# A change to a kernel

A Trainium2 kernel in Tile for eight cores. Each change is traced through the code before it is run; then its result is given, and at the end why.

## The inputs

From the reference program:

~~~python
D_MODEL = 2048
BATCH = 1
SEQ = 1024
DEPTH = 1
D_MIX = D_MODEL
RWKV_W = D_MIX // 2
HGRN_W = D_MIX - RWKV_W
RWKV_HEAD = 64
RWKV_HEADS = RWKV_W // RWKV_HEAD
HGRN_EXPAND = 128
HGRN_HEADS = HGRN_W // HGRN_EXPAND
HGRN_DV = HGRN_W // HGRN_HEADS
DECAY_LORA = 96
A_LORA = 96
CHUNK = 64
NORM_EPS = 1e-6
LNX_EPS = 64e-5
N_RWKV_COLS = 4 * RWKV_W + DECAY_LORA + A_LORA
N_HGRN_COLS = 4 * HGRN_W
N_IN = N_RWKV_COLS + N_HGRN_COLS
kernel_name = "hymba_rwkv7_hgrn2_layer"
_first_inputs = setup_float32
_narrow_inputs = setup_float32
_drawn_inputs = setup_float32
def setup_float32(seed: int = 0) -> dict:
    key = jax.random.key(0)
    ks = jax.random.split(key, 20)
    f32 = jnp.float32
    nrm = lambda k, s, sc: (jax.random.normal(k, s, f32) * sc)
    return {
        "x": nrm(ks[0], (BATCH, SEQ, D_MODEL), 1.0),
        "norm_g": 1.0 + nrm(ks[1], (DEPTH, D_MODEL), 0.02),
        "w_in": nrm(ks[2], (DEPTH, D_MODEL, N_IN), D_MODEL ** -0.5),
        "mu": jax.random.uniform(ks[3], (DEPTH, N_RWKV_COLS), f32, 0.0, 1.0),
        "w0": jax.random.uniform(ks[4], (DEPTH, RWKV_W), f32, -4.0, 0.0),
        "w2": nrm(ks[5], (DEPTH, DECAY_LORA, RWKV_W), 0.1),
        "a0": nrm(ks[6], (DEPTH, RWKV_W), 0.1),
        "a2": nrm(ks[7], (DEPTH, A_LORA, RWKV_W), 0.1),
        "k_k": 0.85 + nrm(ks[8], (DEPTH, RWKV_W), 0.02),
        "k_a": 1.0 + nrm(ks[9], (DEPTH, RWKV_W), 0.02),
        "r_k": nrm(ks[10], (DEPTH, RWKV_HEADS, RWKV_HEAD), 0.1),
        "lnx_w": 1.0 + nrm(ks[11], (DEPTH, RWKV_W), 0.02),
        "lnx_b": nrm(ks[12], (DEPTH, RWKV_W), 0.01),
        "hgrn_norm_g": 1.0 + nrm(ks[13], (DEPTH, HGRN_W), 0.02),
        "lb_param": nrm(ks[14], (DEPTH + 1, HGRN_W), 0.1),
        "w_out": nrm(ks[15], (DEPTH, D_MIX, D_MODEL), D_MIX ** -0.5),
        "final_g": 1.0 + nrm(ks[16], (D_MODEL,), 0.02),
    }
def setup_float32(seed=0):
    import zlib
    import numpy as np
    out = dict(_first_inputs(seed))
    spreads = {}
    factors = {'a0': 4.554,
     'k_k': 8.0,
     'k_a': 8.0,
     'lnx_w': 8.0,
     'lnx_b': 8.0,
     'hgrn_norm_g': 7.459,
     'final_g': 2.899}
    for name, (base, spread) in spreads.items():
        noise = np.random.default_rng([zlib.crc32(name.encode()), seed]).standard_normal(out[name].shape)
        drawn = base * np.exp(spread * noise) if base else spread * noise
        out[name] = __import__('jax').numpy.asarray(drawn.astype(out[name].dtype))
    for name, factor in factors.items():
        out[name] = (out[name] * factor).astype(out[name].dtype)
    return out
def setup_float32(seed=0):
    out = dict(_narrow_inputs(seed))
    wider = {'k_k': 11.39,
     'k_a': 3.76,
     'lnx_w': 5.09,
     'lnx_b': 10.34,
     'hgrn_norm_g': 4.25,
     'final_g': 3.26}
    for name, times in wider.items():
        mean = out[name].mean()
        out[name] = (mean + times * (out[name] - mean)).astype(out[name].dtype)
    return out
def setup_float32(seed=0):
    import zlib
    import numpy as np
    out = dict(_drawn_inputs(seed))
    spreads = {}
    factors = {}
    for name, (base, spread) in spreads.items():
        noise = np.random.default_rng([zlib.crc32(name.encode()), seed]).standard_normal(out[name].shape)
        drawn = base * np.exp(spread * noise) if base else spread * noise
        out[name] = __import__('jax').numpy.asarray(drawn.astype(out[name].dtype))
    for name, factor in factors.items():
        out[name] = (out[name] * factor).astype(out[name].dtype)
    return out
def setup_inputs():
    return {k: jnp.asarray(v).astype(jnp.bfloat16) for k, v in setup_float32(0).items()}
~~~

## The kernel

This version passes the check below.

~~~python
from contextlib import ExitStack
from concourse import mybir
import concourse.bass as bass
from concourse.libnrt import (
    PhysicalAddress,
    get_dma_mask_from_physical,
    logical_to_physical_core_id,
)
from concourse.kernels.custom_comms.mesh import (
    tile_mesh_allgather_device,
    tile_mesh_alltoall_device,
)
F32 = mybir.dt.float32
BF = mybir.dt.bfloat16
AF = mybir.ActivationFunctionType
OP = mybir.AluOpType
RG = [list(range(8))]
ALL = ("core_a", "core_b", "hbm")
RK_COLS = 4096 + 192
NORM_EPS = 1e-6
LNX_EPS = 64e-5
C_W = 0.6065306597126334
def input_shard_spec():
    return {
        "w0": (None, ALL),
        "w2": (None, None, ALL),
        "a0": (None, ALL),
        "a2": (None, None, ALL),
        "k_k": (None, ALL),
        "k_a": (None, ALL),
        "r_k": (None, ALL, None),
        "lnx_w": (None, ALL),
        "lnx_b": (None, ALL),
        "hgrn_norm_g": (None, ALL),
        "lb_param": (None, ALL),
        "w_out": (None, None, ALL),
        "final_g": (ALL,),
    }
def kernel(tc, ins, outs):
    nc = tc.nc
    V, A, G, T, S = nc.vector, nc.scalar, nc.gpsimd, nc.tensor, nc.sync
    A.preload_act_table_set("exp_and_others")
    pid = nc.partition_id()
    x, w_in, out = ins["x"], ins["w_in"], outs[0]
    NS = mybir.DependencyInfo(mybir.DependencyClass.NoSync, mybir.DependencyReason.SCHED_ONLY)
    SY = mybir.DependencyInfo(mybir.DependencyClass.Sync, mybir.DependencyReason.DATA)
    with ExitStack() as es:
        cp = es.enter_context(tc.sbuf_pool(name="const", bufs=1))
        pp = es.enter_context(tc.psum_pool(name="psum", bufs=1))
        def C(shape, dt, name):
            return cp.tile(shape, dt, name=name)
        def H(shape, dt, name, bufs=1, tag=None):
            return hp.tile(shape, dt, name=name, tag=tag or name, bufs=bufs)
        def P(shape, dt, name, tag):
            return pp.tile(shape, dt, name=name, tag=tag, bufs=2)
        yr0 = C([128, 8192], BF, "yr0")
        wo = C([128, 16, 256], BF, "wo")
        xres = C([128, 8, 256], BF, "xres")
        fg = C([128, 256], BF, "fg")
        def flat(t):
            return t[:].rearrange("p a b -> p (a b)")
        wl = flat(wo).rearrange("p (k c) -> p k c", k=16)
        w_lo = w_in[0, :, 4096:4352].rearrange("(k p) c -> p k c", p=128)
        ngr = C([16, 128], BF, "ngr")
        mlr = C([2, 128], BF, "mlr")
        V.memset(mlr[:], 0.0)
        xs = yr0[:, 0:2048]
        for c in range(2):
            cs = slice(1024 * c, 1024 * c + 1024)
            xl_i = S.dma_start(
                out=xs[0:64, cs],
                in_=x[0, 0:512, cs].rearrange("(g r) d -> g r d", g=2)[:, bass.ds(pid * 32, 32), :],
            )
            A.dma_start(out=xs[64:128, cs], in_=x[0, bass.ds(pid * 64 + 512, 64), cs])
        A.dma_start(out=mlr[:, 0:96], in_=ins["mu"][0, 4096:4288].rearrange("(j c) -> j c", c=96))
        ws = [C([128, 16, 128], BF, f"ws{j}") for j in range(8)]
        w_v = w_in[0].rearrange("(k p) c -> p k c", p=128)
        def load_w(j, eng=S):
            base = j * 1024 if j < 4 else RK_COLS + (j - 4) * 1024
            return eng.dma_start(out=ws[j][:], in_=w_v[:, :, bass.ds(pid * 128 + base, 128)])
        wl_i = S.dma_start(out=wl, in_=w_lo)
        tc.add_manual_dep(wl_i.ins, xl_i.ins.name, NS, reason="the tokens first")
        ws1_i = load_w(1)
        tc.add_manual_dep(ws1_i.ins, wl_i.ins.name, NS, reason="in order")
        prow = C([32, 128], BF, "prow")
        V.memset(prow[:], 0.0)
        mu = ins["mu"][0, :]
        A.dma_start(out=prow[0:4, :], in_=mu[0:4096].rearrange("(j c) -> j c", c=1024)[:, bass.ds(pid * 128, 128)])
        ploads = [(prow[i : i + 1, :], ins[n][:, :]) for i, n in ((6, "w0"), (7, "a0"), (8, "k_k"), (9, "k_a"), (11, "lnx_w"), (12, "lnx_b"), (13, "hgrn_norm_g"))]
        ploads.append((prow[10:11, :], ins["r_k"].rearrange("a b c -> a (b c)")))
        ploads.append((prow[14:16, :], ins["lb_param"][:, :]))
        w2s = C([96, 128], BF, "w2s")
        a2s = C([96, 128], BF, "a2s")
        ploads += [(w2s[:], ins["w2"][0]), (a2s[:], ins["a2"][0])]
        def sel(ap, pattern, base, cm, op=OP.is_ge, fill=0.0):
            return G.affine_select(ap, ap, pattern, op, fill, base=base, channel_multiplier=cm)
        def grp(ap, g, lo, hi):
            ng = 128 // g
            n = ap.shape[1] // ng
            sel(ap, [[-g, ng], [0, n]], -lo, 1)
            return sel(ap, [[g, ng], [0, n]], hi - 1, -1)
        ident = C([128, 128], BF, "ident")
        G.memset(ident[:], 0.0)
        sel(ident[:], [[-1, 128]], 0, 1, OP.not_equal, 1.0)
        identb = ident[:].unsqueeze(1)
        G.dma_start(out=ngr[:], in_=ins["norm_g"][0, :].rearrange("(k p) -> k p", p=128))
        for d_, s_ in ploads[0:5]:
            G.dma_start(out=d_, in_=s_)
        on128 = C([128, 128], BF, "on128")
        V.memset(on128[:], 1.0 / 128)
        mbd = C([128, 4, 128], BF, "mbd")
        V.memset(mbd[:], 0.0)
        wup = P([128, 512], F32, "wup", "proj")
        for i_ in range(17):
            T.matmul(wup[:], lhsT=mbd[:, 0, :], rhs=flat(mbd) if i_ < 8 else xs[:, 0:512], start=True, stop=True)
        nhalf = C([128, 1], F32, "nhalf")
        V.memset(nhalf[:], -0.5)
        cb = C([128, 4], F32, "cb")
        for i_, v_ in enumerate((5.545177444479562, LNX_EPS, NORM_EPS, 40.0)):
            V.memset(cb[:, i_ : i_ + 1], v_)
        sq = yr0[:, 2048:4096]
        ssq = C([128, 5], F32, "ssq")
        for c in range(2):
            lo = 1024 * c
            A.activation(sq[:, lo : lo + 544], xs[:, lo : lo + 544], AF.Square, accum_out=ssq[:, 2 * c : 2 * c + 1])
            V.scalar_tensor_tensor(
                sq[:, lo + 544 : lo + 1024], xs[:, lo + 544 : lo + 1024], 1.0, xs[:, lo + 544 : lo + 1024],
                OP.mult, OP.mult, accum_out=ssq[:, 2 * c + 1 : 2 * c + 2],
            )
        for d_, s_ in ploads[5:]:
            ld = S.dma_start(out=d_, in_=s_)
            tc.add_manual_dep(ld.ins, ws1_i.ins.name, NS, reason="in order")
        V.reduce_sum(ssq[:, 4:5], ssq[:, 0:4], axis=mybir.AxisListType.X)
        V.tensor_scalar(ssq[:, 4:5], ssq[:, 4:5], 1.0 / 2048, NORM_EPS, OP.mult, OP.add)
        rs0 = C([128, 1], F32, "rs0")
        G.tensor_tensor(rs0[:], ssq[:, 4:5], nhalf[:, 0:1], OP.pow)
        par = C([128, 34], F32, "par")
        ppg = P([128, 16], BF, "ppg", "rg")
        T.transpose(ppg[:], ngr[:], ident[0:16, 0:16])
        V.tensor_copy(par[:, 16:32], ppg[:])
        drs = C([128, 128], BF, "drs")
        V.tensor_scalar(drs[:], ident[:], rs0[:, 0:1], None, OP.mult)
        hn = flat(xres)
        hnq = hn.rearrange("p (q k j) -> p q k j", q=4, k=16)
        hn0 = hnq[:, 0:2]
        pts = []
        for kq in range(4):
            pt = P([128, 4, 128], F32, "pt", "inv" if kq % 2 else "hg")
            pts.append(pt)
            for k in range(4):
                pt_i = T.matmul(pt[:, k, :], lhsT=xs[:, 128 * (4 * kq + k) : 128 * (4 * kq + k) + 128], rhs=drs[:], start=True, stop=True)
            ng = par[:, 16 + 4 * kq : 20 + 4 * kq]
            if kq == 1:
                for k in range(4):
                    A.activation(
                        hn0[:, :, 4 + k, :], pt[:, k, 0:64].rearrange("p (g j) -> p g j", g=2), AF.Copy, scale=ng[:, k : k + 1],
                    )
                continue
            hn_i = V.tensor_tensor(
                hn0[:, :, 4 * kq : 4 * kq + 4, :].rearrange("p g k j -> p k g j"),
                pt[:, :, 0:64].rearrange("p k (g j) -> p k g j", g=2),
                ng.unsqueeze(2).unsqueeze(3).to_broadcast([128, 4, 2, 32]), OP.mult,
            )
        for kq in range(4):
            if kq == 3:
                for k in range(4):
                    A.activation(
                        hnq[:, 2:4, 12 + k, :], pts[3][:, k, 64:128].rearrange("p (g j) -> p g j", g=2), AF.Copy, scale=par[:, 28 + k : 29 + k],
                    )
                continue
            i_ = V.tensor_tensor(
                hnq[:, 2:4, 4 * kq : 4 * kq + 4, :].rearrange("p g k j -> p k g j"),
                pts[kq][:, :, 64:128].rearrange("p k (g j) -> p k g j", g=2),
                par[:, 16 + 4 * kq : 20 + 4 * kq].unsqueeze(2).unsqueeze(3).to_broadcast([128, 4, 2, 32]), OP.mult,
            )
            tc.add_manual_dep(i_.ins, hn_i.ins.name, NS, reason="the first half goes first")
            hn1_i = i_
        hna_t = [cp.tile([128, 8256], BF, name=f"hna{h}") for h in range(2)]
        hna0 = hna_t[0][:, 0:8192].rearrange("p (g r k j) -> p g r k j", g=2, r=8, k=16)
        hna1 = hna_t[1][:, 0:8192].rearrange("p (r g k j) -> p r g k j", r=8, g=2, k=16)
        def gather(dst, src, stream):
            tile_mesh_allgather_device(tc, dst, src, "R P F -> S P R F", replica_groups=RG, stream=stream)
        for g in range(2):
            gather(hna0[:, g].rearrange("p r k j -> p r (k j)"), hn0[:, g].rearrange("p k j -> p (k j)"), g)
        pml = P([128, 2], BF, "pml", "proj")
        pml_i = T.transpose(pml[:], mlr[:], ident[0:2, 0:2])
        tc.add_manual_dep(pml_i.ins, pt_i.ins.name, NS, reason="the tokens first")
        i_ = V.tensor_copy(par[:, 32:34], pml[:])
        tc.add_manual_dep(i_.ins, hn_i.ins.name, NS, reason="the tokens first")
        lor = C([96, 2, 131], BF, "lor")
        lraw = C([96, 2, 131], BF, "lraw")
        lmx = C([96, 2, 131], BF, "lmx")
        V.memset(lraw[:], 0.0)
        for ty in range(2):
            pl = P([128, 128], F32, "pl", "rg")
            for q in (slice(0, 2), slice(2, 4)) if ty == 0 else (slice(0, 4),):
                for k in range(16):
                    T.matmul(
                        pl[0:96, 32 * q.start : 32 * q.stop].rearrange("p (g j) -> p g j", j=32),
                        lhsT=wl[:, k, 96 * ty : 96 * ty + 96], rhs=hnq[:, q, k, :], start=k == 0, stop=k == 15,
                    )
            mul = par[0:96, 32 + ty : 33 + ty]
            w = lraw[:, ty, :]
            A.activation(w[:, 0:66].rearrange("p (g j) -> p g j", g=2)[:, :, 1:33], pl[0:96, 0:64].rearrange("p (g j) -> p g j", g=2), AF.Copy)
            V.tensor_copy(w[:, 67:131], pl[0:96, 64:128])
            d = (lor if ty else lmx)[:, ty, 1:131]
            V.tensor_tensor(d, w[:, 0:130], w[:, 1:131], OP.subtract)
            V.scalar_tensor_tensor(d, d, mul, w[:, 1:131], OP.mult, OP.add)
            V.tensor_scalar(lor[:, ty, 0:34:33], w[:, 32:66:33], mul, None, OP.mult)
            lor_i = V.tensor_scalar(lor[:, ty, 66:67], w[:, 130:131], mul, None, OP.mult)
            if ty == 0:
                V.tensor_copy(lor[:, 0, 1:68:33], d[:, 0:67:33])
                A.activation(lor[:, 0, 2:68].rearrange("p (g j) -> p g j", g=2)[:, :, 0:31], d[:, 1:67].rearrange("p (g j) -> p g j", g=2)[:, :, 0:31], AF.Tanh)
                A.activation(lor[:, 0, 68:131], d[:, 67:130], AF.Tanh)
        lora = yr0[0:96, 4096:6192].rearrange("p (r a t) -> p r a t", r=8, a=2)
        gather(lora.rearrange("p r a t -> p r (a t)"), lor[:].rearrange("p a t -> p (a t)"), 2)
        ppar = P([128, 32], BF, "ppar", "rg")
        T.transpose(ppar[:], prow[:], ident[0:32, 0:32])
        V.tensor_copy(par[:, 0:16], ppar[:, 0:16])
        der = C([128, 16], F32, "der")
        V.tensor_scalar(der[:, 0:4], par[:, 0:4], -1.0, 1.0, OP.mult, OP.add)
        V.tensor_scalar(der[:, 4:6], par[:, 6:8], 0.5, None, OP.mult)
        V.tensor_scalar(der[:, 6:7], par[:, 9:10], 0.5, None, OP.mult)
        V.tensor_scalar(der[:, 7:8], par[:, 9:10], -0.5, 1.0, OP.mult, OP.add)
        V.tensor_tensor(der[:, 11:12], par[:, 14:15], par[:, 15:16], OP.subtract)
        phase_a = []
        phase_a.append(A.activation(der[:, 12:13], der[:, 11:12], AF.Tanh, scale=0.5))
        V.tensor_scalar(der[:, 13:14], der[:, 12:13], -0.5, 0.5, OP.mult, OP.add)
        V.tensor_scalar(der[:, 14:15], der[:, 12:13], 0.5, 0.5 + 2.4e-7, OP.mult, OP.add)
        def full(name, v, dt=BF):
            t = C([128, 128], dt, name)
            i_ = G.memset(t[:], v)
            tc.add_manual_dep(i_.ins, lor_i.ins.name, SY, reason="the gathers go first")
            return t
        bd1 = full("bd1", 1.0)
        sel(bd1[:], [[-64, 2], [0, 64]], 0, 1)
        sel(bd1[:], [[64, 2], [0, 64]], 63, -1)
        m_lt = full("m_lt", 1.0)
        sel(m_lt[:], [[1, 128]], -1, -1)
        m_tt1 = full("m_tt1", 0.0)
        G.memset(m_tt1[:].rearrange("p (g j) -> p g j", j=2)[:, :, 1], 1.0)
        grp(m_tt1[:], 2, 0, 1)
        sel(m_tt1[:], [[-1, 128]], 0, 1, OP.not_equal, 1.0)
        LEVELS = (2, 4, 8, 16, 32, 64)
        m_p, p1b = {}, {}
        for m in LEVELS:
            m_p[m] = C([128, 64], BF, f"m_p{m}")
            i_ = G.memset(m_p[m][:], 1.0)
            tc.add_manual_dep(i_.ins, lor_i.ins.name, SY, reason="the gathers go first")
            grp(m_p[m][:], 2 * m, m, 2 * m)
            sel(m_p[m][:], [[-2 * m, 64 // m], [-1, m]], 0, 1, OP.not_equal, 1.0)
            p1b[m] = C([128, 8, 128], BF, f"p1_{m}")
            i_ = V.tensor_copy(p1b[m][:], identb.to_broadcast([128, 8, 128]))
            tc.add_manual_dep(i_.ins, lor_i.ins.name, NS, reason="the norm goes first")
        bd64 = C([128, 128], BF, "bd64")
        V.tensor_scalar(bd64[:], bd1[:], 1.0 / 64, None, OP.mult)
        cen = C([128, 128], BF, "cen")
        V.tensor_tensor(cen[:], ident[:], bd64[:], OP.subtract)
        zer = C([128, 128], BF, "zer")
        V.memset(zer[:], 0.0)
        scm1 = C([128, 4, 129], BF, "scm1")
        V.memset(scm1[:], 1.0)
        V.memset(scm1[:, :, 0:1], 0.0)
        scm2 = C([128, 4, 128], BF, "scm2")
        V.memset(scm2[:], 1.0)
        V.memset(scm2[:, :, 0:1], 0.0)
        nbd = C([128, 4, 128], F32, "nbd")
        V.memset(nbd[:], 0.0)
        for j in (0, 2, 5, 6, 4, 3, 7):
            ld = load_w(j)
            tc.add_manual_dep(ld.ins, lor_i.ins.name, SY, reason="the gathers go first")
        hn1_go = G.tensor_copy(hn[0:1, 1024:1025], hn[0:1, 1024:1025])
        tc.add_manual_dep(hn1_go.ins, ld.ins.name, SY, reason="the sections go first")
        gather(hna_t[1][:, 0:8192].rearrange("p (r f) -> p r f", r=8), hn[:, 1024:2048], 3)
        scr = C([1, 1], BF, "scr")
        hn1_in = G.tensor_copy(scr[:], hna_t[1][0:1, 0:1])
        m_h = {}
        for m in (8, 4):
            m_h[m] = C([128, 128], BF, f"m_h{m}")
            ms = G.memset(m_h[m][:], 0.0)
            if m == 8:
                tc.add_manual_dep(ms.ins, lor_i.ins.name, SY, reason="the gathers go first")
            else:
                tc.add_manual_dep(ms.ins, mask_i.ins.name, NS, reason="in order")
            G.memset(m_h[m][:].rearrange("p (g j) -> p g j", j=2 * m)[:, :, m : 2 * m], 1.0)
            mask_i = grp(m_h[m][:], 2 * m, 0, m)
        m_d4 = C([128, 128], BF, "m_d4")
        ms = G.memset(m_d4[:], 1.0)
        tc.add_manual_dep(ms.ins, mask_i.ins.name, NS, reason="in order")
        grp(m_d4[:], 4, 0, 4)
        sel(m_d4[:], [[1, 128]], 0, -1)
        def pc(i):
            return par[:, i : i + 1]
        def dc(i):
            return der[:, i : i + 1]
        def firsts(r0, r1, a0, a1, e0, e1):
            return lora[:, r0:r1, a0:a1, 1 + 33 * e0 : 2 + 33 * (e1 - 1) : 33]
        def lasts(r0, r1, e0, e1):
            return lora[:, r0:r1, :, 33 * e0 : 1 + 33 * (e1 - 1) : 33]
        V.tensor_tensor(firsts(1, 8, 0, 2, 0, 3), firsts(1, 8, 0, 2, 0, 3), lasts(0, 7, 0, 3), OP.add)
        V.tensor_tensor(firsts(0, 1, 0, 2, 1, 3), firsts(0, 1, 0, 2, 1, 3), lasts(7, 8, 0, 2), OP.add)
        A.activation(firsts(0, 8, 0, 1, 0, 3), firsts(0, 8, 0, 1, 0, 3), AF.Tanh)
        lw_h = [C([128, 4, 129], F32, f"lw{h}") for h in range(2)]
        ta_h = [C([128, 512], BF, f"ta{h}") for h in range(2)]
        lw_aff = []
        pw_mm = []
        for h in range(2):
            pw = P([128, 512], F32, "pw", "inv" if h else "hg")
            pa = P([128, 512], F32, "pa", "inv" if h else "hg")
            for ps, w_, ty in ((pw, w2s, 0), (pa, a2s, 1)):
                for g in range(2 - h):
                    lo, n_ = (67, 64) if h else (1 + 33 * g, 32)
                    mm_i = T.matmul(ps[:, 256 * g : 256 * g + 8 * n_], lhsT=w_[:], rhs=lora[:, :, ty, lo : lo + n_], start=True, stop=True)
                    pw_mm.append(mm_i)
            V.memset(lw_h[h][:, :, 0:1], 0.0)
            lwv = lw_h[h][:, :, 1:129]
            phase_a.append(A.activation(lwv, pw[:].rearrange("p (b t) -> p b t", b=4), AF.Tanh, scale=0.5, bias=dc(4)))
            lw_aff.append(V.tensor_scalar(lwv, lwv, 0.5, 0.5, OP.mult, OP.add))
            phase_a.append(A.activation(ta_h[h][:], pa[:], AF.Tanh, scale=0.5, bias=dc(5)))
        pre6 = A.preload_act_table_set("natural_log_exp_and_others")
        for a_ in phase_a:
            tc.add_manual_dep(pre6.ins, a_.ins.name, NS, reason="act table order")
        exps = []
        def act(*a, **k):
            i_ = A.activation(*a, **k)
            if a[2] in (AF.Exp, AF.Ln):
                exps.append(i_)
                tc.add_manual_dep(i_.ins, pre6.ins.name, NS, reason="act table order")
            return i_
        hp = es.enter_context(tc.sbuf_pool(name="half", bufs=1, reuse_waits="tile"))
        late = [
            (wo[:], ins["w_out"][0].rearrange("(k p) c -> p k c", p=128)),
            (xres[:], x[0].rearrange("(n t) d -> t n d", t=128)[:, :, bass.ds(pid * 256, 256)]),
            (fg[:], ins["final_g"][:].unsqueeze(0).to_broadcast([128, 256])),
        ]
        for d_, s_ in late:
            ld = S.dma_start(out=d_, in_=s_)
            tc.add_manual_dep(ld.ins, hn1_in.ins.name, SY, reason="the gathers go first")
        carry = C([128, 4], BF, "carry")
        hs_f = C([128, 128], F32, "hs_f")
        V.memset(hs_f[:], 0.0)
        state = {}
        st0 = C([128, 128], BF, "st0")
        V.memset(st0[:], 0.0)
        state["r"] = st0
        def v4(ap):
            return ap.rearrange("p (b t) -> p b t", b=4)
        def proj(h, j):
            ps = P([128, 512], F32, "proj", "proj")
            if h == 0 and j == 1:
                for g in range(2):
                    for k in range(16):
                        mm_i = T.matmul(
                            ps[:, 256 * g : 256 * g + 256], lhsT=ws[j][:, k, :], rhs=hna0[:, g, :, k, :], start=k == 0, stop=k == 15
                        )
                for i_ in pw_mm:
                    tc.add_manual_dep(i_.ins, mm_i.ins.name, NS, reason="the projection goes first")
                return ps
            for k in range(16):
                rhs = hna1[:, :, :, k, :] if h else hna0[:, :, :, k, :].rearrange("p g r j -> p (g r) j")
                T.matmul(ps[:], lhsT=ws[j][:, k, :], rhs=rhs, start=k == 0, stop=k == 15)
            return ps
        def mixed(h, j):
            ps = proj(h, j)
            mp = H([128, 513], BF, "mp", 2)
            first = h == 0
            if h == 0:
                V.memset(mp[:, 0:1], 0.0)
            else:
                V.tensor_copy(mp[:, 0:1], carry[:, j : j + 1])
            cp_i = act(mp[:, 1:513], ps[:], AF.Copy, scale=pc(j))
            if first and j != 1:
                tc.add_manual_dep(cp_i.ins, phase_a[-1].ins.name, NS, reason="lora first")
            if h == 0:
                cy_i = V.tensor_copy(carry[:, j : j + 1], mp[:, 512:513])
            o = H([128, 512], BF, f"mx{j}")
            st_i = V.scalar_tensor_tensor(o[:], ps[:], dc(j), mp[:, 0:512], OP.mult, OP.add)
            return o
        def sigm(o, z):
            e_ = H([128, 512], F32, "sg", 2)
            zc = H([128, 512], BF, "tmp", 2)
            V.tensor_scalar(zc[:], z[:], -40.0, None, OP.max)
            act(e_[:], zc[:], AF.Exp, scale=-1.0)
            act(e_[:], e_[:], AF.Ln, bias=1.0)
            act(o[:], e_[:], AF.Exp, scale=-1.0)
        def tokmajor(src, dst, tag):
            pt = P([128, 4, 128], BF, "ptk", tag)
            for b in range(4):
                T.transpose(pt[:, b, :], src[:, 128 * b : 128 * b + 128], ident[:])
            act(dst, pt[:], AF.Copy)
        def rwkv(h):
            R = {}
            lw, ta = lw_h[h], ta_h[h]
            gc = H([128, 4, 129], F32, "gc")
            V.tensor_tensor_scan(
                gc[:].rearrange("p b t -> p (b t)"), scm1[:].rearrange("p b t -> p (b t)"),
                lw[:].rearrange("p b t -> p (b t)"), 0.0, OP.mult, OP.add,
            )
            wr = H([128, 3, 4], F32, "wr", 2)
            act(wr[:, 0, :], gc[:, :, 64], AF.Exp, scale=-C_W)
            gd = lw
            V.tensor_tensor(gd[:], gc[:], gc[:, :, 64:65].to_broadcast([128, 4, 129]), OP.subtract)
            act(wr[:, 1, :], gd[:, :, 128], AF.Exp, scale=-C_W)
            V.tensor_tensor(wr[:, 2, 0:3], wr[:, 1, 0:3], wr[:, 0, 1:4], OP.mult)
            V.tensor_copy(wr[:, 2, 3:4], wr[:, 1, 3:4])
            e_p = H([128, 512], BF, "e_p")
            e_c = H([128, 512], BF, "e_c")
            e_n = H([128, 512], BF, "e_n")
            act(v4(e_p[:]), gd[:, :, 0:128], AF.Exp, scale=-C_W)
            act(v4(e_n[:]), gd[:, :, 1:129], AF.Exp, scale=C_W)
            act(v4(e_c[:]), gd[:, :, 1:129], AF.Exp, scale=-C_W)
            kx = mixed(h, 1)
            kkr = H([128, 512], BF, "kkr")
            V.tensor_scalar(kkr[:], kx[:], pc(8), None, OP.mult)
            ksq = H([128, 512], BF, "tmp", 2)
            V.tensor_tensor(ksq[:], kkr[:], kkr[:], OP.mult)
            pn = P([128, 512], F32, "pn", "rg")
            T.matmul(pn[:], lhsT=bd1[:], rhs=ksq[:], start=True, stop=True)
            nn = H([128, 512], F32, "fr")
            V.tensor_scalar(nn[:], pn[:], 1e-24, 1.4e14, OP.max, OP.min)
            act(nn[:], nn[:], AF.Ln, scale=65536.0)
            nb = H([128, 512], BF, "tmp", 2)
            act(nb[:], nn[:], AF.Exp, scale=-0.5, bias=cb[:, 0:1])
            kkn = H([128, 512], BF, "kkn")
            V.tensor_tensor(kkn[:], kkr[:], nb[:], OP.mult)
            alp = H([128, 512], BF, "alp")
            V.tensor_tensor(alp[:], kkn[:], e_p[:], OP.mult)
            bet = H([128, 512], BF, "bet")
            aneg = H([128, 512], BF, "tmp", 2)
            V.tensor_scalar(aneg[:], ta[:], -0.5, -0.5, OP.mult, OP.add)
            V.tensor_tensor(bet[:], kkn[:], aneg[:], OP.mult)
            V.tensor_tensor(bet[:], bet[:], e_n[:], OP.mult)
            k2 = H([128, 512], BF, "k2")
            V.tensor_scalar(k2[:], ta[:], dc(6), dc(7), OP.mult, OP.add)
            V.tensor_tensor(k2[:], k2[:], kx[:], OP.mult)
            kh = H([128, 512], BF, "kh")
            V.tensor_tensor(kh[:], k2[:], e_n[:], OP.mult)
            rx = mixed(h, 0)
            rh = H([128, 512], BF, "rh")
            V.tensor_tensor(rh[:], rx[:], e_c[:], OP.mult)
            rk = H([128, 512], BF, "rk")
            V.tensor_scalar(rk[:], rx[:], pc(10), None, OP.mult)
            V.tensor_tensor(rk[:], rk[:], k2[:], OP.mult)
            def amat(l, r, hd, dst, pool):
                ps = P([128, 4, 128], F32, "pam", "rg")
                for b in range(4):
                    T.matmul(
                        ps[:, b, :],
                        lhsT=l[64 * hd : 64 * hd + 64, 128 * b : 128 * b + 128],
                        rhs=r[64 * hd : 64 * hd + 64, 128 * b : 128 * b + 128],
                        start=True, stop=True,
                    )
                if pool:
                    act(dst, ps[:], AF.Copy)
                    G.affine_select(dst, dst, [[0, 4], [1, 128]], OP.is_ge, 0.0, base=0, channel_multiplier=-1)
                else:
                    V.tensor_tensor(dst, ps[:], m_lt[:].unsqueeze(1).to_broadcast([128, 4, 128]), OP.mult)
            lt = H([128, 8, 128], BF, "lt")
            tm = H([128, 8, 128], BF, "tm")
            tt = H([128, 8, 128], BF, "tt")
            ak = H([128, 8, 128], BF, "ak")
            rb = H([128, 8, 128], BF, "rb")
            rkm = H([128, 8, 128], BF, "rkm")
            def hs(t, hd):
                return t[:, 4 * hd : 4 * hd + 4, :]
            for hd in range(2):
                amat(bet, alp, hd, hs(lt, hd), False)
            V.tensor_tensor(lt[:], lt[:], identb.to_broadcast([128, 8, 128]), OP.add)
            V.tensor_tensor(tt[:], lt[:], m_tt1[:].unsqueeze(1).to_broadcast([128, 8, 128]), OP.mult)
            ptm = P([128, 8, 128], BF, "ptm", "inv")
            for i in range(8):
                T.transpose(ptm[:, i, :], tt[:, i, :], ident[:])
            act(tm[:], ptm[:], AF.Copy)
            for m in LEVELS:
                def hc(ap, q):
                    if len(ap.shape) == 3:
                        return ap.rearrange("p i (g q m) -> p i g q m", q=2, m=m)[:, :, :, q, :]
                    return ap.rearrange("p (g q m) -> p g q m", q=2, m=m)[:, :, q, :]
                def pgm(ap):
                    return ap.rearrange("p i (g m) -> p i g m", m=m)
                p1 = p1b[m]
                pq = P([128, 8, 64], F32, "pq", "inv")
                for i in range(8):
                    T.matmul(pq[:, i, :], lhsT=lt[:, i, :], rhs=hc(tm[:, i, :], 0), start=True, stop=True)
                V.tensor_tensor(
                    hc(p1[:], 0), pgm(pq[:]),
                    m_p[m][:].rearrange("p (g m) -> p g m", m=m).unsqueeze(1).to_broadcast([128, 8, 64 // m, m]), OP.mult,
                )
                if m < 64:
                    pt2 = P([128, 8, 64], F32, "pt2", "inv")
                    for i in range(8):
                        T.matmul(pt2[:, i, :], lhsT=tt[:, i, :], rhs=hc(p1[:, i, :], 0), start=True, stop=True)
                pqt = P([128, 8, 64], F32, "pqt", "inv")
                for i in range(8):
                    T.matmul(pqt[:, i, :], lhsT=p1[:, i, :], rhs=hc(tt[:, i, :], 1), start=True, stop=True)
                if m < 64:
                    act(hc(tm[:], 0), pgm(pt2[:]), AF.Copy)
                act(hc(tt[:], 1), pgm(pqt[:]), AF.Copy)
            vx = mixed(h, 2)
            xa = H([128, 4, 2, 128], BF, "xa")
            tokmajor(alp, xa[:, :, 1, :], "rg")
            bt_t = H([128, 4, 128], BF, "bt_t")
            tokmajor(bet, bt_t[:], "rg")
            kh_t = H([128, 4, 128], BF, "kh_t")
            tokmajor(kh, kh_t[:], "rg")
            vx_t = H([128, 4, 128], BF, "vx_t")
            tokmajor(vx, vx_t[:], "rg")
            for hd in range(2):
                amat(kh, alp, hd, hs(ak, hd), False)
                amat(bet, rh, hd, hs(rb, hd), True)
                amat(kh, rh, hd, hs(rkm, hd), True)
            pbn = P([128, 512], F32, "pbn", "rg")
            T.matmul(pbn[:], lhsT=bd1[:], rhs=rk[:], start=True, stop=True)
            bon = H([128, 512], BF, "bon", 1, "kkr")
            V.tensor_tensor(bon[:], pbn[:], vx[:], OP.mult)
            px = P([128, 4, 128], F32, "px", "rg")
            for b in range(4):
                for hd in range(2):
                    sl = slice(64 * hd, 64 * hd + 64)
                    T.matmul(px[:, b, sl], lhsT=ak[:, 4 * hd + b, :], rhs=vx_t[:, b, sl], start=True, stop=True)
            act(xa[:, :, 0, :], px[:], AF.Copy)
            ua = H([128, 4, 2, 128], BF, "ua", 1, "tm")
            for bb in range(2):
                pu = P([128, 2, 2, 128], F32, "pu", "inv")
                for b2 in range(2):
                    for hd in range(2):
                        b, sl = 2 * bb + b2, slice(64 * hd, 64 * hd + 64)
                        T.matmul(pu[:, b2, :, sl], lhsT=tt[:, 4 * hd + b, :], rhs=xa[:, b, :, sl], start=True, stop=True)
                act(ua[:, 2 * bb : 2 * bb + 2], pu[:], AF.Copy)
            pm = P([128, 4, 128], F32, "pm", "inv")
            pnn = P([128, 4, 128], F32, "pnn", "inv")
            for b in range(4):
                T.matmul(pm[:, b, :], lhsT=ua[:, b, 1, :], rhs=bt_t[:, b, :], start=True, stop=True)
            for b in range(4):
                T.matmul(pnn[:, b, :], lhsT=bt_t[:, b, :], rhs=ua[:, b, 0, :], start=True, stop=False)
                T.matmul(pnn[:, b, :], lhsT=kh_t[:, b, :], rhs=vx_t[:, b, :], start=False, stop=True)
            for hd in range(2):
                sl = slice(64 * hd, 64 * hd + 64)
                V.tensor_tensor(mbd[sl, :, sl], pm[sl, :, sl], ident[sl, sl].unsqueeze(1).to_broadcast([64, 4, 64]), OP.add)
                V.tensor_tensor(nbd[sl, :, sl], pnn[sl, :, sl], wr[sl, 2, :].unsqueeze(2).to_broadcast([64, 4, 64]), OP.mult)
            pr = P([128, 4, 128], F32, "pr", "rg")
            for b in range(4):
                for hd in range(2):
                    sl = slice(64 * hd, 64 * hd + 64)
                    T.matmul(pr[sl, b, :], lhsT=ua[:, b, 1, sl], rhs=rb[:, 4 * hd + b, :], start=True, stop=True)
            rt = H([128, 4, 128], BF, "rt", 1, "e_c")
            V.tensor_tensor(rt[:], pr[:], v4(rh[:]), OP.add)
            py = P([128, 4, 128], F32, "py", "rg")
            for b in range(4):
                for hd in range(2):
                    sl = slice(64 * hd, 64 * hd + 64)
                    T.matmul(py[sl, b, :], lhsT=ua[:, b, 0, sl], rhs=rb[:, 4 * hd + b, :], start=b == 0, stop=False, skip_group_check=True)
                    T.matmul(py[sl, b, :], lhsT=vx_t[:, b, sl], rhs=rkm[:, 4 * hd + b, :], start=False, stop=False, skip_group_check=True)
            st = state["r"]
            if h == 1:
                st0_ = H([128, 128], BF, "st", 6)
                V.tensor_scalar(st0_[:], st[:], wr[:, 0, 0:1], None, OP.mult)
                st = st0_
            for b in range(4):
                if not (h == 1 and b == 3):
                    pst = P([128, 128], F32, "pst", "inv")
                    T.matmul(pst[:], lhsT=mbd[:, b, :], rhs=st[:], start=True, stop=True)
                    stn = H([128, 128], BF, "st", 6)
                    V.scalar_tensor_tensor(stn[:], pst[:], wr[:, 2, b : b + 1], nbd[:, b, :], OP.mult, OP.add)
                T.matmul(py[:, b, :], lhsT=st[:], rhs=rt[:, b, :], start=False, stop=b == 3, skip_group_check=True)
                st = stn
            state["r"] = st
            yb = H([128, 512], BF, "yb", 2, "tmp")
            act(yb[:], py[:].rearrange("p b t -> p (b t)"), AF.Copy)
            pc_ = P([128, 512], F32, "pc_", "rg")
            T.matmul(pc_[:], lhsT=cen[:], rhs=yb[:], start=True, stop=True)
            ysq = H([128, 512], BF, "tmp", 2)
            act(ysq[:], pc_[:], AF.Square)
            pv = P([128, 512], F32, "pv", "rg")
            T.matmul(pv[:], lhsT=bd64[:], rhs=ysq[:], start=True, stop=True)
            rv = H([128, 512], F32, "fr")
            act(rv[:], pv[:], AF.Ln, bias=cb[:, 1:2])
            act(rv[:], rv[:], AF.Exp, scale=-0.5)
            yn = H([128, 512], BF, "yn", 2)
            V.tensor_tensor(yn[:], pc_[:], rv[:], OP.mult)
            V.tensor_scalar(yn[:], yn[:], pc(11), pc(12), OP.mult, OP.add)
            V.tensor_tensor(yn[:], yn[:], bon[:], OP.add)
            R["yn"] = yn
            return R
        def gate_r(h):
            gx = mixed(h, 3)
            gs = H([128, 512], BF, "gs", 1, "e_n")
            sigm(gs, gx)
            return gx, gs
        def gate_h(h):
            pg = proj(h, 7)
            hg = H([128, 512], BF, "hgt", 1, "hq")
            act(hg[:], pg[:], AF.Copy)
            gh = H([128, 512], BF, "gh", 1, "e_p")
            sigm(gh, hg)
            return hg, gh
        def fill(am, mask, ps):
            V.copy_predicated(am[:], mask[:].bitcast(mybir.dt.uint16).unsqueeze(1).to_broadcast([128, 4, 128]), ps[:])
        def hgrn(h):
            pf = proj(h, 5)
            fe = H([128, 512], F32, "fe")
            act(fe[:], pf[:], AF.Relu, bias=cb[:, 3:4])
            act(fe[:], fe[:], AF.Exp, scale=-1.0, bias=cb[:, 3:4])
            fs_ = H([128, 512], F32, "f32b")
            act(fs_[:], fe[:], AF.Ln, bias=1.0)
            act(fs_[:], fs_[:], AF.Exp, scale=-1.0)
            hk = H([128, 512], BF, "hk")
            V.scalar_tensor_tensor(hk[:], fe[:], dc(13), fs_[:], OP.mult, OP.mult)
            act(fs_[:], fs_[:], AF.Ln, scale=dc(13), bias=dc(14))
            gg = H([128, 512], F32, "gg")
            V.tensor_tensor_scan(gg[:], scm2[:].rearrange("p b t -> p (b t)"), fs_[:], 0.0, OP.mult, OP.add)
            g4 = v4(gg[:])
            kd = H([128, 512], BF, "kd")
            for b in range(4):
                act(kd[:, 128 * b : 128 * b + 128], gg[:, 128 * b : 128 * b + 128], AF.Exp, scale=-1.0, bias=gg[:, 128 * b + 127 : 128 * b + 128])
            V.tensor_tensor(kd[:], kd[:], hk[:], OP.mult)
            kd_t = H([128, 4, 128], BF, "kd_t")
            tokmajor(kd, kd_t[:], "hg")
            egc = H([128, 4], F32, "egc")
            act(egc[:], g4[:, :, 127], AF.Exp)
            pi = proj(h, 6)
            hv = H([128, 512], BF, "hv")
            act(hv[:], pi[:], AF.Copy)
            hv_t = H([128, 4, 128], BF, "hv_t")
            tokmajor(hv, hv_t[:], "hg")
            pks = P([128, 4, 128], F32, "pks", "hg")
            for b in range(4):
                T.matmul(pks[:, b, :], lhsT=kd_t[:, b, :], rhs=hv_t[:, b, :], start=True, stop=True)
            hsb = H([128, 4, 128], BF, "hsb")
            V.tensor_copy(hsb[:, 0, :], hs_f[:])
            for b in range(4):
                if b < 3:
                    V.scalar_tensor_tensor(hsb[:, b + 1, :], hs_f[:], egc[:, b : b + 1], pks[:, b, :], OP.mult, OP.add)
                V.scalar_tensor_tensor(hs_f[:], hs_f[:], egc[:, b : b + 1], pks[:, b, :], OP.mult, OP.add)
            pqr = proj(h, 4)
            hq = H([128, 512], BF, "hq")
            act(hq[:], pqr[:], AF.Copy)
            q0 = H([128, 512], BF, "q0")
            act(q0[:], gg[:], AF.Exp)
            V.tensor_tensor(q0[:], q0[:], hq[:], OP.mult)
            pa1 = P([128, 4, 128], F32, "pa1", "hg")
            T.matmul(pa1[:], lhsT=zer[:], rhs=hq[:], start=True, stop=False, skip_group_check=True)
            for m in (64, 32, 16, 8, 4):
                ng = 512 // (2 * m)
                def sp(t, q):
                    return t[:].rearrange("p (g q m) -> p g q m", q=2, m=m)[:, :, q, :]
                dd = H([128, 512], F32, "dd", 2)
                gvw = gg[:].rearrange("p (g w) -> p g w", w=2 * m)
                G.tensor_tensor(
                    dd[:].rearrange("p (g w) -> p g w", w=2 * m), gvw, gvw[:, :, m - 1 : m].to_broadcast([128, ng, 2 * m]), OP.subtract
                )
                ee = H([128, 512], BF, "ee", 3)
                act(sp(ee, 0), sp(dd, 0), AF.Exp, scale=-1.0)
                act(sp(ee, 1), sp(dd, 1), AF.Exp)
                V.tensor_tensor(sp(ee, 0), sp(ee, 0), sp(hk, 0), OP.mult)
                V.tensor_tensor(sp(ee, 1), sp(ee, 1), sp(hq, 1), OP.mult)
                if m >= 16:
                    for b in range(4):
                        for g in range(64 // m):
                            o = 2 * m * g
                            T.matmul(
                                pa1[o : o + m, b, o + m : o + 2 * m],
                                lhsT=ee[:, 128 * b + o : 128 * b + o + m],
                                rhs=ee[:, 128 * b + o + m : 128 * b + o + 2 * m],
                                start=False, stop=(m == 16 and b == 3 and g == 3), skip_group_check=True,
                            )
                    if m == 16:
                        am = H([128, 4, 128], BF, "am")
                        act(am[:], pa1[:], AF.Copy)
                else:
                    pl_ = P([128, 4, 128], F32, "plv", "hg")
                    for b in range(4):
                        eb = ee[:, 128 * b : 128 * b + 128]
                        T.matmul(pl_[:, b, :], lhsT=eb, rhs=eb, start=True, stop=True)
                    fill(am, m_h[m], pl_)
            d4 = H([128, 512], F32, "dd", 2)
            gv4 = gg[:].rearrange("p (g w) -> p g w", w=4)
            G.tensor_tensor(d4[:].rearrange("p (g w) -> p g w", w=4), gv4, gv4[:, :, 1:2].to_broadcast([128, 128, 4]), OP.subtract)
            qd = H([128, 512], BF, "ee", 3)
            kdd = H([128, 512], BF, "ee", 3)
            act(qd[:], d4[:], AF.Exp)
            act(kdd[:], d4[:], AF.Exp, scale=-1.0)
            V.tensor_tensor(qd[:], qd[:], hq[:], OP.mult)
            V.tensor_tensor(kdd[:], kdd[:], hk[:], OP.mult)
            pd = P([128, 4, 128], F32, "plv", "hg")
            for b in range(4):
                sl = slice(128 * b, 128 * b + 128)
                T.matmul(pd[:, b, :], lhsT=kdd[:, sl], rhs=qd[:, sl], start=True, stop=True)
            fill(am, m_d4, pd)
            po = P([128, 4, 128], F32, "po", "hg")
            for b in range(4):
                T.matmul(po[:, b, :], lhsT=hsb[:, b, :], rhs=q0[:, 128 * b : 128 * b + 128], start=True, stop=False)
                T.matmul(po[:, b, :], lhsT=hv_t[:, b, :], rhs=am[:, b, :], start=False, stop=True)
            osq = H([128, 512], BF, "osq", 3, "ee")
            act(osq[:], po[:].rearrange("p b t -> p (b t)"), AF.Square)
            pms = P([128, 512], F32, "pms", "hg")
            T.matmul(pms[:], lhsT=on128[:], rhs=osq[:], start=True, stop=True)
            rm = H([128, 512], F32, "fe")
            act(rm[:], pms[:], AF.Ln, bias=cb[:, 2:3])
            act(rm[:], rm[:], AF.Exp, scale=-0.5)
            on = H([128, 512], BF, "on", 2)
            V.scalar_tensor_tensor(on[:], po[:].rearrange("p b t -> p (b t)"), pc(13), rm[:], OP.mult, OP.mult)
            return on
        ysb = [[C([128, 512], BF, f"ysb{h}{ty}") for ty in range(2)] for h in range(2)]
        yrt = {}
        for ty in range(2):
            yrt[0, ty, 0] = yr0[:, 4096 * ty : 4096 * ty + 4096].rearrange("p (r t) -> p r t", r=8)
        for (ty, u), j in (((0, 0), 1), ((0, 1), 0), ((1, 0), 2), ((1, 1), 5)):
            yrt[1, ty, u] = flat(ws[j]).rearrange("p (r t) -> p r t", r=8)
        def exchange(h, ty, y, g):
            V.tensor_tensor(y[:], y[:], g[0][:], OP.mult)
            V.tensor_tensor(ysb[h][ty][:], y[:], g[1][:], OP.mult)
            if h == 0:
                gather(yrt[0, ty, 0], ysb[h][ty][:], ty)
            else:
                for u in range(2):
                    gather(yrt[1, ty, u], ysb[h][ty][:, 256 * u : 256 * u + 256], 4 + 2 * ty + u)
        oas = {}
        last = {}
        def after(eng, i_):
            if eng in last:
                tc.add_manual_dep(i_.ins, last[eng].ins.name, NS, reason="order of the output stage")
            last[eng] = i_
        def part(n, ps, ty, opens=True):
            for k in range(8 * ty, 8 * ty + 8):
                if n < 4:
                    l_ = yrt[0, ty, 0][:, k % 8, 128 * n : 128 * n + 128]
                else:
                    l_ = yrt[1, ty, (n - 4) // 2][:, k % 8, 128 * (n % 2) : 128 * (n % 2) + 128]
                i_ = T.matmul(ps, lhsT=l_, rhs=wo[:, k, :], start=opens and k == 0, stop=k == 15, skip_group_check=True)
        opp = {}
        def first_type(n):
            opp[n] = P([128, 256], F32, "oproj", "proj" if n < 6 else "inv")
            part(n, opp[n], 0)
        def outproj(n):
            if n < 4:
                opp[n] = P([128, 256], F32, "oproj", "proj")
                part(n, opp[n], 0)
            part(n, opp[n], 1)
            ob = H([128, 258], BF, "ob", 4)
            hs = H([128, 256], F32, "hs", 2)
            after("v", V.tensor_tensor(hs[:], opp[n][:], xres[:, n, :], OP.add))
            hsq = H([128, 256], BF, "hsq", 2)
            after("a", act(hsq[:], hs[:], AF.Square, accum_out=ob[:, 256:258].bitcast(F32)))
            after("v", V.tensor_tensor(ob[:, 0:256], hs[:], fg[:], OP.mult))
            oas[n] = hna_t[n // 4][:, 2064 * (n % 4) : 2064 * (n % 4) + 2064].rearrange("p (r c) -> p r c", r=8)
            obs[n] = ob[:]
        obs = {}
        def send_home(pieces):
            rows = hna_t[pieces[0] // 4][:].rearrange("p (s c) -> p s c", c=258)[:, 8 * (pieces[0] % 4) : 8 * (pieces[-1] % 4) + 8, :]
            V.memset(rows[:, :, 256:258], 0.0)
            if pieces[-1] % 4 == 3:
                V.memset(hna_t[pieces[0] // 4][:, 8192:8254], 0.0)
            with tc.collective(
                replica_groups=RG, shared_outs=[oas[m] for m in pieces], sems=len(pieces), stream=("home", pieces[0])
            ) as cc:
                for arm in tc.SwitchCoreId([mybir.EngineType.Pool]):
                    r, node = arm.logical % 8, arm.node_id_4
                    phys = [logical_to_physical_core_id(arm.logical - r + i, node) for i in range(8)]
                    masks = [get_dma_mask_from_physical(p, phys[0]) for p in phys]
                    home = PhysicalAddress.from_phys(phys[0], node_id=node)
                    for m, sem in zip(pieces, cc.sems):
                        cc.remote_dma(
                            oas[m].bitcast(F32)[:, r, :], obs[m].bitcast(F32), remote_sem=sem,
                            dma_engine_mask=masks[r], pid=home.pnc, routing_id=home.rid,
                        )
                    if r == 0:
                        for m, sem in zip(pieces, cc.sems):
                            cc.wait_inc(sem, sum(k.bit_count() for k in masks), acquire=[oas[m].bitcast(F32)])
        srs = {}
        def stats(n):
            sr = srs[n] = H([128, 2], F32, "sr", 4)
            after("v", V.reduce_sum(sr[:, 0:1], oas[n][:, :, 256:258].bitcast(F32).rearrange("p r o -> p (r o)"), axis=mybir.AxisListType.X))
            after("a", act(sr[:, 1:2], sr[:, 0:1], AF.Ln, scale=1.0 / 2048, bias=cb[:, 2:3]))
            after("a", act(sr[:, 1:2], sr[:, 1:2], AF.Exp, scale=-0.5))
        def write(n):
            ov = oas[n][:, :, 0:256]
            after("v", V.tensor_scalar(ov, ov, srs[n][:, 1:2], None, OP.mult))
            return S.dma_start(out=out[0, 128 * n : 128 * n + 128, :].rearrange("t (r c) -> t r c", r=8), in_=ov)
        def last_gate():
            gz = H([128, 512], BF, "gs", 1, "e_n")
            for u in range(2):
                sl = slice(256 * u, 256 * u + 256)
                ps = P([128, 256], F32, "ph", "rg")
                for k in range(16):
                    T.matmul(ps[:], lhsT=ws[7][:, k, :], rhs=hna1[:, 4 * u : 4 * u + 4, :, k, :], start=k == 0, stop=k == 15)
                zc = H([128, 256], BF, "tmp", 2)
                V.tensor_scalar(zc[:], ps[:], -40.0, None, OP.max)
                e_ = H([128, 256], F32, "sg", 2)
                act(e_[:], zc[:], AF.Exp, scale=-1.0)
                act(e_[:], e_[:], AF.Ln, bias=1.0)
                act(e_[:], e_[:], AF.Exp, scale=-1.0)
                V.tensor_tensor(gz[:, sl], e_[:], ps[:], OP.mult)
            return gz
        R0 = rwkv(0)
        o0 = hgrn(0)
        exchange(0, 0, R0["yn"], gate_r(0))
        exchange(0, 1, o0, gate_h(0))
        R1 = rwkv(1)
        exchange(1, 0, R1["yn"], gate_r(1))
        o1 = hgrn(1)
        for n in range(4):
            outproj(n)
        gz = last_gate()
        send_home([0, 1, 2, 3])
        last.clear()
        for u in range(2):
            sl = slice(256 * u, 256 * u + 256)
            after("v", V.tensor_tensor(ysb[1][1][:, sl], o1[:, sl], gz[:, sl], OP.mult))
            gather(yrt[1, 1, u], ysb[1][1][:, sl], 6 + u)
            if u == 0:
                stats(0)
                write(0)
        for n in range(4, 8):
            first_type(n)
        for n in range(1, 4):
            stats(n)
        late = [write(n) for n in range(1, 4)][1:]
        for n in range(4, 8):
            outproj(n)
            if n in (4, 7):
                tc.add_manual_dep(late.pop(0).ins, last["a"].ins.name, SY, reason="the pieces go first")
        send_home([4, 5, 6, 7])
        for n in range(4, 8):
            stats(n)
            write(n)
~~~

## The check

Each version is built for the chip and then run in the instruction-level simulator with its race detector on. The run must end, and the outputs must be finite and agree with the reference within bounds. A version can fail by a data race, a semaphore race, a deadlock, NaN or inf, wrong values, a read of memory that it has not written, or a refusal by the build. The simulator fills memory that was never written with NaN and refuses most reads of bytes that still belong to an earlier tile. Tile gives a tile its slot at its first write; tiles of one tag take their slots in the order in which the code first writes them, while other ready work may be reordered; a deadlock over slots is found when the kernel is built. The race detector takes semaphore waits and drains, with what follows from them, as order. Queue order serves between TensorE's matmuls and transposes, except in the row-tile case below; on another engine it does not order a compute instruction's write after an earlier compute instruction's read, whatever the distance. It also counts as data races, when nothing orders them, two engines on one PSUM bank and 32-partition quadrant, reads included; two matmuls from different row tiles of one tiling mode into one bank and quadrant; and two Pool instructions in which different Q7 cores both read or both write the same 16 partitions, the cores being counted from each operand's start partition. A wait on an engine's compute instruction covers its earlier compute instructions. Most reads of SBUF or PSUM bytes last written under another tensor's name are refused, padding included.

## Change 1, to the kernel above

~~~diff
--- before.py
+++ after.py
@@ -729,13 +729,9 @@
                     l_ = yrt[1, ty, (n - 4) // 2][:, k % 8, 128 * (n % 2) : 128 * (n % 2) + 128]
                 i_ = T.matmul(ps, lhsT=l_, rhs=wo[:, k, :], start=opens and k == 0, stop=k == 15, skip_group_check=True)
         opp = {}
-        def first_type(n):
-            opp[n] = P([128, 256], F32, "oproj", "proj" if n < 6 else "inv")
+        def outproj(n):
+            opp[n] = P([128, 256], F32, "oproj", "proj")
             part(n, opp[n], 0)
-        def outproj(n):
-            if n < 4:
-                opp[n] = P([128, 256], F32, "oproj", "proj")
-                part(n, opp[n], 0)
             part(n, opp[n], 1)
             ob = H([128, 258], BF, "ob", 4)
             hs = H([128, 256], F32, "hs", 2)
@@ -749,7 +745,7 @@
         def send_home(pieces):
             rows = hna_t[pieces[0] // 4][:].rearrange("p (s c) -> p s c", c=258)[:, 8 * (pieces[0] % 4) : 8 * (pieces[-1] % 4) + 8, :]
             V.memset(rows[:, :, 256:258], 0.0)
-            if pieces[-1] % 4 == 3:
+            if pieces[-1] == 7:
                 V.memset(hna_t[pieces[0] // 4][:, 8192:8254], 0.0)
             with tc.collective(
                 replica_groups=RG, shared_outs=[oas[m] for m in pieces], sems=len(pieces), stream=("home", pieces[0])
@@ -799,27 +795,25 @@
         R1 = rwkv(1)
         exchange(1, 0, R1["yn"], gate_r(1))
         o1 = hgrn(1)
-        for n in range(4):
+        gz = last_gate()
+        for n in range(2):
             outproj(n)
-        gz = last_gate()
-        send_home([0, 1, 2, 3])
-        last.clear()
+        send_home([0, 1])
         for u in range(2):
             sl = slice(256 * u, 256 * u + 256)
             after("v", V.tensor_tensor(ysb[1][1][:, sl], o1[:, sl], gz[:, sl], OP.mult))
             gather(yrt[1, 1, u], ysb[1][1][:, sl], 6 + u)
-            if u == 0:
-                stats(0)
-                write(0)
-        for n in range(4, 8):
-            first_type(n)
-        for n in range(1, 4):
+        for n in range(2):
             stats(n)
-        late = [write(n) for n in range(1, 4)][1:]
+            write(n)
+        for n in range(2, 4):
+            outproj(n)
+        send_home([2, 3])
         for n in range(4, 8):
             outproj(n)
-            if n in (4, 7):
-                tc.add_manual_dep(late.pop(0).ins, last["a"].ins.name, SY, reason="the pieces go first")
+            if n in (4, 6):
+                stats(n // 2)
+                write(n // 2)
         send_home([4, 5, 6, 7])
         for n in range(4, 8):
             stats(n)
~~~

### Trace

1. Hunks in order.
 - `first_type` goes. `outproj(n)` now allocates `"oproj"` under tag `"proj"` for every n and runs both `part` calls itself. Touches PSUM tags `proj` and `inv`.
 - In `send_home`, the guard of the memset of columns 8192:8254 goes from `pieces[-1] % 4 == 3` to `pieces[-1] == 7`. Touches `hna_t[0]` and `hna_t[1]`.
 - `last_gate()` moves before the output stage. `send_home` runs for [0, 1], [2, 3] and [4..7]. `last.clear()` goes, `stats`/`write` move, and the two Sync manual deps on late writes go.

2. PSUM slots of tag `proj`. Do the eight `oproj` tiles block each other? Two slots serve them: n=0 in slot A, n=1 in B, n=2 back in A after `V.tensor_tensor(hs[:], opp[n][:], xres[:, n, :], OP.add)` and the matmuls of n=0, and n=7 in B after n=5. Each tile's only reader is that add, which comes inside the same `outproj(n)` before the next allocation of its slot. The group starts at `start=opens and k == 0` in `part(n, opp[n], 0)` and ends at k=15 in `part(n, opp[n], 1)`, so 16 matmuls accumulate over one bank, the first clearing the bits. No other group shares the slot while it is open.

3. Order of the second-half pieces. `part(4, ps, 1)` reads `yrt[1, 1, 0]`, written by `gather(yrt[1, 1, u], ...)`. That gather stands before the loop `for n in range(4, 8)`. Pieces 0 to 3 read `yrt[0, ty, 0]`, gathered in the first half. The sources exist in every case.

4. `last_gate` earlier. It reads `hna1` and `ws[7]` and uses tags `rg`, `tmp`, `sg` and `e_n`. Its `gz` takes `e_n` after the `gs` of `gate_r(1)`, whose last reader is `exchange(1, 0, ...)`, already written above. Home sends into `hna_t[1]` belong only to pieces 4 to 7, sent last, so `hna1` is still intact there.

5. Ring tags. `ob` has 4 slots: n=4 takes the slot of n=0, whose reader is the remote DMA of `send_home([0, 1])`, written earlier. n=6 takes that of n=2, read by `send_home([2, 3])`, also earlier. `sr` has 4: stats run 0, 1, then 2 at n=4 (`n // 2`), 3 at n=6, then 4..7. stats(4) reuses the slot of stats(0), whose reader is `write(0)`. No tile waits on a later one.

6. Could core 0's wait form a cycle across cores? In the arm, r=0 alone runs `cc.wait_inc` for the sends of every r. The other cores' sends of 0 and 1 depend on `outproj(0)` and `outproj(1)`, which need yrt of the first half and `yrt[0, 1, 0]`, not the later gather of `yrt[1, 1, u]`. Core 0's Pool then goes on to that gather. The `after` chain on V runs pieces 0, 1, the gate products, stats 0 and 1 and writes, pieces 2, 3, 4, then stats 2. stats(2) needs the sends of 2, which precede it on every core. No cycle appears in the printed lines. The semaphore count is 2+2+4, the same eight as 4+4, with each collective under its own `("home", pieces[0])` stream.

7. The stat columns. `rows` for [0, 1] is slots 0:16, for [2, 3] is 8·2=16 to 8·3+8=32, and for [4..7] is 0:32 of `hna_t[1]`. With width 258, the 32 slots fill 32·258=8256 columns, the full tile. All `256:258` pairs get zero, the last at 8254:8256.

8. The guarded memset, with numbers. `hna_t[0]` is `[128, 8256]`. The gathers write `hna_t[0][:, 0:8192]`. The last slot (piece 3, r=7) spans 31·258=7998 to 8256, with data 7998:8254 and stats 8254:8256. Thus 8192:8254, the last 62 data columns, is not covered by the gathers nor by the memset of `rows[:, :, 256:258]`. Who writes them now? For pieces [2, 3], `pieces[-1] == 7` is false, so the memset on `hna_t[0]` is skipped. For [4..7] it runs, but on `hna_t[7's tile]`, that is `hna_t[1]`. Before, [0, 1, 2, 3] met `3 % 4 == 3` and zeroed them.

9. Does the remote DMA fill them? `home = PhysicalAddress.from_phys(phys[0], node_id=node)` with phys[0] the core `arm.logical - r`, the group's first. All eight arms send `obs[m]` into `oas[m][:, r, :]` at that one core; `if r == 0` alone waits. So on core 0 the 62 columns arrive from core 7. On cores 1 to 7 nothing arrives in their own `hna_t[0]`.

10. Is the region read on those cores? `stats(3)` reads only 256:258, zeroed. But `write(3)`, called at n=6 outside any core switch, runs `V.tensor_scalar(ov, ov, srs[n][:, 1:2], None, OP.mult)` with `ov = oas[n][:, :, 0:256]`. For r=7 that is 7998:8254, which includes 8192:8254. `cp` has bufs=1 and the tile has a name of its own, so no other line writes those bytes under its name. The read takes never-written bytes on seven cores, which the simulator holds as NaN, and the DMA would then carry them to `out`. On core 0 the same read is covered by the received data. For pieces 0 and 1, all columns are below 16·258=4128 and were written by the gathers. Piece 7 has its memset.

11. Removed deps. The two Sync edges from the last `"a"` instruction to late writes carried the reason "the pieces go first"; the writes still depend on their scaling op by tile tracking. `last.clear()` removal only lengthens the NoSync chain, and the chain follows code order.

12. Weighing. Slots, streams, gathers and the wait on core 0 show no fault. The lost initialisation is certain on every schedule: cores 1 to 7 read 62 columns of `hna_t[0]` in `write(3)` that nothing wrote. It shows as NaN only because of the unwritten fill; the read itself is met first. Forecast: a failure as a read of memory never written, with NaN in the output as the nearest alternative label.

Verdict before the run: it reads memory that it has not written, or goes out of bounds (chance of passing: 4 in 100).

### Result

The version read memory that it had not written, or went out of bounds.

~~~text
concourse.bass_interp.WorkerFailure: Worker process crashed during simulation: 2 (exit code 1), 3 (exit code 1), 4 (exit code 1), 5 (exit code 1), 6 (exit code 1), 7 (exit code 1), 8 (exit code 1)
Worker 2 raised RuntimeError: Attempt to read data for sbuf tensor hna0_230 (id: 32) accessed memory that's partially uninitialized
(The other workers' errors are in this exception's `raised`, and on stderr.)
~~~

## Trying a fix

Steps 8 to 10 found it. `hna0_230` is `hna_t[0]`; workers 2 to 8 are the seven cores other than core 0, where `write(3)` reads columns 8192:8254. The guard `pieces[-1] == 7` skipped them; it must also hold for `[2, 3]`, before its collective opens.

~~~diff
--- before.py
+++ after.py
@@ -746,5 +746,5 @@
             rows = hna_t[pieces[0] // 4][:].rearrange("p (s c) -> p s c", c=258)[:, 8 * (pieces[0] % 4) : 8 * (pieces[-1] % 4) + 8, :]
             V.memset(rows[:, :, 256:258], 0.0)
-            if pieces[-1] == 7:
+            if pieces[-1] % 4 == 3:
                 V.memset(hna_t[pieces[0] // 4][:, 8192:8254], 0.0)
             with tc.collective(
~~~

The guard is true for `[2, 3]` and `[4, 5, 6, 7]` and false for `[0, 1]`, so each of the two tiles gets its 62 columns zeroed once, before the collective that fills its last slot. The regrouped sends stay. The remaining risk is a race or a wrong order among the three home streams and the gathers, which the read in `write(3)` could have hidden; the slots and counts traced show none. Chance of passing: 87 in 100.

The patched version passed the check.

The check passed, so initialising columns 8192:8254 of `hna_t[0]` suffices there; the patched version was not run on a chip. That `write(3)` was the reading instruction rests on the code, since the message names only the tensor. The patch cures the lost initialisation and gives up no part of the regrouped sends. Dropping the guard altogether would also cover those columns, with one needless repeat on `hna_t[0]`.

## Why change 1 failed

A tile that VectorE reads whole on every core, as `write(3)` and its fellows do here, must be filled on every core to pass this check, whatever a remote DMA brings to one of them. Before the change, pieces 0 to 3 went home in one call, whose last piece satisfied the remainder test, so the tail past the gathers was zeroed on all eight cores.

On a chip the seven cores would scale stale bytes into their own `out`, as they already do with columns left from the gathers; by the code, only the checker objects, provided the first core's output is the result.

The trace in hindsight. The forecast was right. Steps 8 to 10 decided it, and their columns, slot starts and core count recompute as stated.

One step is false. Step 6 treats "core 0's wait" as `r=0 alone runs cc.wait_inc` and follows Pool past it; in fact the call executes nothing and holds no engine: core 0's later accesses to the `acquire=` buffers wait. Its conclusion of no cycle stands: the patched version differs from the failing one only in the guard, has the same sends and announced counts, and ran to its end.

To carry over. When a call that initialises part of a buffer under a guard is split into smaller calls, evaluate its guard for every new argument list, and check the bytes that no other local write or gather fills on the cores that get no home send but still run the reads.
